# A change to a kernel

A Trainium2 kernel in raw Bass. Each change is traced through the code before it is run; then its result is given, and at the end why.

## The inputs

From the reference program:

~~~python
D_MODEL = 1024
BATCH = 1
SEQ = 512
DEPTH = 2
N_ATTN_HEADS = 4
QK_NOPE_DIM = 128
QK_ROPE_DIM = 64
QK_HEAD_DIM = QK_NOPE_DIM + QK_ROPE_DIM
V_HEAD_DIM = 128
Q_RANK = 256
KV_RANK = 128
ATTN_WIDTH = N_ATTN_HEADS * V_HEAD_DIM
ROPE_THETA = 10000.0
Q_BLOCK = 128
CONV_CH = 512
CONV_WIDTH = 31
CONV_PAD = CONV_WIDTH // 2
D_MIX = ATTN_WIDTH + CONV_CH
IN_WIDTH = Q_RANK + KV_RANK + QK_ROPE_DIM + 2 * CONV_CH
N_EXPERTS = 16
CAPACITY_FACTOR = 2
EXPERT_FF = 1024
N_MOD = 6
EPS = 1e-6
DEPTH_2 = 1
N_MEM = 256
CHUNK = 128
A_GROUPS = 8
A_WIDTH = 1024
A_GROUP_DIM = A_WIDTH // A_GROUPS
B_HEADS = 10
B_WIDTH = 1280
B_HEAD_DIM = B_WIDTH // B_HEADS
CONV_WIDTH_2 = 4
LRU_C = 8.0
C_HEADS = 4
C_HEAD_DIM = 256
C_WIDTH = C_HEADS * C_HEAD_DIM
N_BRANCH = 3
IN_WIDTH_2 = 2 * A_WIDTH + 2 * B_WIDTH + C_WIDTH + N_BRANCH * D_MODEL
SPLIT_POINTS = (A_WIDTH, 2 * A_WIDTH, 2 * A_WIDTH + B_WIDTH, 2 * A_WIDTH + 2 * B_WIDTH,
                2 * A_WIDTH + 2 * B_WIDTH + C_WIDTH)
def setup_inputs(seed=0):
    out = dict(first_inputs(seed))
    for name, value in second_inputs(seed + 1).items():
        if name != "x":
            out[name + "_2"] = value
    return out
def setup_inputs(seed=0):
    import zlib
    import numpy as np
    out = dict(_drawn_inputs(seed))
    spreads = {}
    factors = {'q_latent_g': 8.0,
     'kv_latent_g': 3.834,
     'q_head_g': 7.658,
     'k_head_g': 7.41,
     'conv_b': 5.205,
     'conv_norm_b': 8.0}
    for name, (base, spread) in spreads.items():
        noise = np.random.default_rng([zlib.crc32(name.encode()), seed]).standard_normal(out[name].shape)
        drawn = base * np.exp(spread * noise) if base else spread * noise
        out[name] = __import__('jax').numpy.asarray(drawn.astype(out[name].dtype))
    for name, factor in factors.items():
        out[name] = (out[name] * factor).astype(out[name].dtype)
    return out
~~~

## The kernel

This version passes the check below. Parts that the changes do not touch are left out, as marked.

~~~python
import math
from contextlib import ExitStack
import concourse.bass as bass
from concourse import mybir
F32 = mybir.dt.float32
I32 = mybir.dt.int32
ALU = mybir.AluOpType
ACT = mybir.ActivationFunctionType
AX_X = mybir.AxisListType.X
P = 128
D = 1024
KT = D // P
S = 512
# ... lines 14 to 20 left out
CT = CONV_CH // P
PAD = TAPS // 2
YW = S + 2 * PAD
EXPERTS, CAP = 16, 64
PAIRS = EXPERTS // 2
IN_ORDER = (0, 1, 2, 3, 4, 5, 8, 9, 10, 11, 6, 7)
# ... lines 27 to 115 left out
def load_mixer(sp, A, M, ahead):
    src = A["w_kv_2"][0].rearrange("(k p) n -> p k n", p=P)
    for i in range(SLOTS):
        sp.dma_start(first_mixer_chunk(M, i), src[:, :, 2 * P * i:2 * P * (i + 1)]).then_inc(ahead["slot_in"][i], 16)
# ... lines 120 to 126 left out
    for name in ("b_o_2", "ln_in_g_2", "ln_in_b_2", "ln_mem_g_2", "ln_mem_b_2", "ln1_g_2", "ln1_b_2", "ln2_g_2", "ln2_b_2"):
        src = A[name] if len(A[name].shape) == 1 else A[name].rearrange("a d -> (a d)")
        sp.dma_start(rows2[row:row + KT, :], src.rearrange("(k p) -> k p", p=P)).then_inc(ahead["rows_in2"], 16)
        row += KT
def prologue(nc, A, sem, M):
# ... lines 132 to 146 left out
    with nc.Block() as block:
# ... lines 148 to 190 left out
        def _(dve):
# ... lines 192 to 202 left out
            step(dve.tensor_scalar(turns, turns, ROUND, None, ALU.subtract))
            for part in (TWO_PI_A, TWO_PI_B, TWO_PI_C):
                step.settle()
                step(dve.scalar_tensor_tensor(ang, turns, -part, ang, ALU.mult, ALU.add))
# ... lines 207 to 220 left out
def layer(nc, A, sem, M, l, ahead):
# ... lines 222 to 329 left out
    with nc.Block() as block:
# ... lines 331 to 397 left out
        def _(pool):
# ... lines 399 to 405 left out
            def outputs_rest(n, first):
# ... lines 407 to 409 left out
                pool.tensor_tensor(ye_lo, ye, ye_hi.bitcast(F32), ALU.subtract).then_inc(ye_lo_ready, 1)
# ... lines 411 to 413 left out
            with pool.If(l > DEPTH - 2):
                pool.wait_ge(kv_split, 1)
                pool.tensor_tensor(kv_low, h_tok[:, 0:SLOT], kv_high.bitcast(F32), ALU.subtract)
                for kt in range(KT):
                    pool.wait_ge(memT_split, kt + 1)
                    pool.tensor_tensor(memT_low[:, kt, :], memT[:, kt, :], memT_high[:, kt, :].bitcast(F32), ALU.subtract)
# ... lines 420 to 781 left out
        def _(act):
# ... lines 783 to 788 left out
            def w_in_split_tile(at_tile):
                i, high = IN_ORDER[at_tile], w_in_high[at_tile % 3]
# ... lines 791 to 794 left out
                if i < IN_TILES - 1:
                    act.activation(high, w_in[i], ACT.Copy).then_inc(w_in_split, 1)
                else:
                    act.activation(high.rearrange("p k (a n) -> p k a n", a=2),
# ... lines 799 to 831 left out
            for i in range(10):
                act.wait_ge(qk_mm, i + 1)
                src = ps[:, i % 6, :]
                if i < 6 and i % 3 < 2:
                    h = 2 * (i // 3) + i % 3
                    act.activation(sqs[:, h, :], src, ACT.Square)
                    act.activation(qn[:, h, :], src, ACT.Identity, scale=vec[:, QHG:QHG + 1]).then_inc(qk_ev, 1)
                elif i < 6:
                    act.activation(sqs[:, 4 + i // 3, :], src, ACT.Square)
                    act.activation(qr[:, i // 3, :], src, ACT.Identity, scale=vec[:, QRG:QRG + 1]).then_inc(qk_ev, 1)
                else:
                    act.activation(sqs[:, i, :], src, ACT.Square)
                    act.activation(kn[:, i - 6, :], src, ACT.Identity, scale=vec[:, KHG:KHG + 1]).then_inc(qk_ev, 1)
# ... lines 845 to 954 left out
        def _(dve):
# ... lines 956 to 974 left out
            def convolve():
                last = [0] * CT
                for n, (c, t) in enumerate(tap_order()):
                    w, src = convw[:, t * CT + c:t * CT + c + 1], ypad[:, c, t:t + S]
                    if t == 0:
                        dve.wait_ge(dve_proj, c + 1)
                        op = dve.tensor_scalar(acc[:, c, :], src, w, vec[:, CB + c:CB + c + 1], ALU.mult, ALU.add)
                    else:
                        dve.wait_ge(conv_tap, last[c])
                        op = dve.scalar_tensor_tensor(acc[:, c, :], src, w, acc[:, c, :], ALU.mult, ALU.add)
# ... lines 985 to 987 left out
            def w_in_rest(at_tile):
# ... lines 989 to 993 left out
                high = w_in_high[at_tile % 3].bitcast(F32)
                if i < IN_TILES - 1:
                    dve.tensor_tensor(w_in_low[i], w_in[i], high, ALU.subtract).then_inc(w_in_ready, 1)
                else:
                    dve.wait_ge(proj, IN_ORDER.index(2 * CT) + 1)
                    dve.tensor_tensor(w_in_low[2 * CT].rearrange("p k (a n) -> p k a n", a=2), w_in[i].unsqueeze(2).to_broadcast([P, KT, 2, ROPE]),
                                      high.rearrange("p k (a n) -> p k a n", a=2), ALU.subtract).then_inc(w_in_ready, 1)
            for i in range(2):
                w_in_rest(i)
            for kt in range(KT):
                dve.wait_ge(h_split, kt + 1)
                dve.tensor_tensor(h_low[:, kt, :], hT[:, kt, :], h_high[:, kt, :].bitcast(F32), ALU.subtract).then_inc(h_low_ready, 1)
# ... lines 1006 to 1064 left out
            def mix_rest(n):
# ... lines 1066 to 1069 left out
                dve.tensor_tensor(mix_low[:, kt, :], mix[:, kt, :], mix_high[:, kt, :].bitcast(F32), ALU.subtract).then_inc(mix_ready, 1)
            for i in range(4 * HEADS + 1):
# ... lines 1072 to 1092 left out
                if 7 <= i < 7 + KT:
                    kt = i - 7
                    dve.wait_ge(w_out_split, kt + 1)
                    dve.tensor_tensor(w_out_low[:, kt, :], w_out[:, kt, :], w_out_high[kt].bitcast(F32), ALU.subtract).then_inc(w_out_ready, 1)
# ... lines 1097 to 1128 left out
            dve.tensor_tensor(lg[:], lg[:], mx[:, 0:TT].unsqueeze(2).to_broadcast([P, TT, EXPERTS]), ALU.subtract).then_inc(r_sub, 1)
# ... lines 1130 to 1136 left out
            for n in range(CAP // 8):
                src = work if n else ps[0:EXPERTS, 6, :]
                step.settle()
                step(dve.max(top8[:], src))
                step.settle()
                step(dve.match_replace(work, top8[:], src, -1.0))
# ... lines 1143 to 1189 left out
            with dve.If(l > DEPTH - 2):
# ... lines 1191 to 1201 left out
                for t in range(MT):
                    dve.tensor_scalar(mem_tok[:, t], mem_tok[:, t], mem_mv[:, 2 * t:2 * t + 1], mem_rstd[:, t:t + 1], ALU.subtract, ALU.mult).then_inc(mem_norm, 1)
            pair_of_experts(PAIRS - 1, False, True)
            add_pair(PAIRS - 1)
def memory(nc, ctx):
# ... lines 1207 to 1209 left out
    for name, shape in dict(xT=[P, KT, S], const=[P, C_ALL], ones=[P, P]).items():
        M[name] = ctx.enter_context(nc.sbuf_tensor(name, shape, F32))
    return M
def memory1(nc, ctx, M):
    M = dict(M)
    shared = dict(hy=[P, 2 * KT * S], h_tok=[P, TT * D], one_hot_T=[P, EXPERTS * S], ring=[P, 6 * TT * D])
    with ExitStack() as rounded:
        halves = dict(ring=[P, 3 * TT * D], ring2=[P, 3 * TT * D])
        for name, shape in {**shared, **halves}.items():
            M[name + "_r"] = rounded.enter_context(nc.sbuf_tensor(name + "_r", shape, FR))
    for name, shape in dict(
# ... lines 1221 to 1225 left out
    ).items():
        M[name] = ctx.enter_context(nc.sbuf_tensor(name, shape, F32))
# ... lines 1228 to 1240 left out
SLOTS, SLOT = 4, KT * 2 * P
# ... lines 1242 to 1249 left out
def second(nc, A, sem, M, ahead_of):
# ... lines 1251 to 1287 left out
    w_split, w_ready, x_split, x_ready, u_split, u_low_ready, ob_split, ob_low_ready, y_split, y_low_ready, x_whole = (
        sem(n) for n in ("w_split", "w_ready", "x_split", "x_ready", "u_split", "u_low_ready", "ob_split", "ob_low_ready", "y_split", "y_low_ready", "x_whole"))
# ... lines 1290 to 1309 left out
    def chunk(src, used, count):
        chunks.append(src)
        last_use.append((used, count))
    CH_H, CH_V, CH_U, CH_K = {}, {}, {}, {}
    for h in range(B_HEADS):
        if h < 2:
            for n in (range(KV_BEFORE), range(KV_BEFORE, 8))[h]:
                CH_K[n] = len(chunks)
                chunk(cols("w_kv_2", 2 * P * n), kv_mm, 2 * n + 2)
        CH_H[h] = len(chunks)
        chunk(two("w_in_2", Z_X, B_W, h * P), bz_mm, 2 * h + 2)
        if h in V_SLOTS:
            n = V_SLOTS.index(h)
            CH_V[n] = len(chunks)
            chunk(cols("w_in_2", Z_V + 2 * P * n), v_mm, TT * (n + 1))
        if h in U_SLOTS:
            n = U_SLOTS.index(h)
            CH_U[n] = len(chunks)
            chunk(cols("w_in_2", Z_U + 2 * P * n), u_mm, 2 * n + 2)
    CH_MA = len(chunks)
    for n in range(4):
        chunk(cols("w_in_2", Z_M + 2 * P * n), mz_mm, 2 * n + 2)
        chunk(cols("p_a_2", 2 * P * n), m_mm, 2 * n + 2)
    CH_MB = len(chunks)
    for n in range(4):
        chunk(cols("w_in_2", Z_M + D + 2 * P * n), mz_mm, KT + 2 * n + 2)
        for dt in (2 * n, 2 * n + 1):
            chunk(cols("p_b_2", P * dt, P), m_mm, KT + dt + 1)
    CH_Q = len(chunks)
    for n in range(4):
        chunk(cols("w_in_2", Z_Q + 2 * P * n), q_mm, 2 * n + 2)
    CH_ZC = len(chunks)
    for n in range(4):
        chunk(cols("w_in_2", Z_M + 2 * D + 2 * P * n), mz_mm, 2 * KT + 2 * n + 2)
    CH_PC = len(chunks)
    for n in range(4):
        chunk(cols("p_c_2", 2 * P * n), m_mm, 2 * KT + 2 * n + 2)
    CH_O = len(chunks)
    for n in range(4):
        chunk(cols("w_o_2", 2 * P * n), wo_mm, 2 * n + 2)
    CH_E = len(chunks)
    def slot_of(tensors, i):
        src = chunks[i]
        k, n = src.shape[1], math.prod(src.shape[2:])
        return tensors[i % SLOTS][:, 0:k * n].rearrange("p (k n) -> p k n", k=k)
    def high_of(i):
        if i > 0:
            return slot_of(w_high, i)
        return ahead_of["halves"][0].rearrange("p (k n) -> p k n", k=KT)
    def low_half(i):
        if i > 0:
            return slot_of(w_low, i)
        return ahead_of["halves"][1].rearrange("p (k n) -> p k n", k=KT)
    def landed_chunk(i):
        return ahead_of["chunk"][i] if i < SLOTS else slot_of(raw, i)
    sizes = [16 * (2 if len(src.shape) == 4 else 1) for src in chunks]
    def landed(i):
        return sum(sizes[i % SLOTS:i + 1:SLOTS])
    with nc.Block() as block:
        @block.sync
        def _(sp):
            for a in range(GROUPS_A // 2):
                sp.dma_start(w_s[:, a], A["w_s_2"][0, 2 * a:2 * a + 2].rearrange("g t s -> t g s")).then_inc(ws_in, 16)
            sp.dma_start(w_a, A["w_a_2"][0].rearrange("h i j -> i h j")).then_inc(wab_in, 16)
            sp.dma_start(w_x, A["w_x_2"][0].rearrange("h i j -> i h j")).then_inc(wab_in, 16)
            for i, src in enumerate(chunks):
                if i < SLOTS:
                    continue
                if i == CH_ZC:
                    sp.wait_ge(m_mm, 2 * KT)
                    sp.wait_ge(kv_out, 16)
                    sp.dma_start(v[:], A["mem_kv"]).then_inc(kv_back, 16)
                sp.wait_ge(*last_use[i - SLOTS])
                dst = slot_of(raw, i)
                if len(src.shape) == 3:
                    sp.dma_start(dst, src).then_inc(slot_in[i % SLOTS], 16)
                else:
                    for a in range(2):
                        sp.dma_start(dst[:, :, a * P:(a + 1) * P], src[:, :, a, :]).then_inc(slot_in[i % SLOTS], 16)
                if i == CH_K[7] + SLOTS:
                    sp.wait_ge(kv_ready, 16)
                    sp.dma_start(A["mem_kv"], kv_whole).then_inc(kv_out, 16)
        @block.gpsimd
        def _(pool):
            for i in range(2):
                zero = pool.memset(xpad[i][:, 0:TAPS_B - 1], 0.0)
# ... lines 1396 to 1402 stand in the diff
                low(i, slot_of(w_low, i), landed_chunk(i), slot_of(w_high, i))
            pool.wait_ge(kv_mm, 16)
            for dst, src in ((bv_row, A["b_in_2"][:, Z_V:Z_V + A_W]), (lvg_row, A["ln_v_g_2"]), (lvb_row, A["ln_v_b_2"]),
                             (bs_row, A["b_s_2"].rearrange("a g t -> a (g t)"))):
                pool.dma_start(dst, src.to_broadcast([P, D])).then_inc(bc_in, 16)
            pool.wait_ge(ws_kept, 2)
            pool.affine_select(out=wT[:], in_=wT[:], compare_op=ALU.is_ge, fill=0.0, base=0, pattern=[[0, GROUPS_A], [1, P]], channel_multiplier=-1).then_inc(wT_ready, 1)
            pool.wait_ge(w_ready, CH_MA - 1)
            for i in range(CH_MA, CH_E):
                low(i, slot_of(w_low, i), landed_chunk(i), slot_of(w_high, i))
        @block.tensor
        def _(pe):
            def passes(out, terms, ready=None):
                for n, (s_high, s_low, m_high, m_low) in enumerate(terms):
                    if ready is not None:
                        pe.wait_ge(ready[0], ready[1] + (n + 1))
                    pe.matmul(out, s_high, m_high, start=(n == 0), stop=False)
                    pe.matmul(out, s_high, m_low, start=False, stop=False)
                    mm = pe.matmul(out, s_low, m_high, start=False, stop=(n == len(terms) - 1))
                return mm
            def feature_tile(bank, i, n, high, low, ready=None):
                pe.wait_ge(w_ready, i)
                h, l, tile = slot_of(w_high, i), slot_of(w_low, i), slice(n * P, (n + 1) * P)
                return passes(ps[:, bank, :], [(h[:, k, tile], l[:, k, tile], high[k], low[k]) for k in range(chunks[i].shape[1])], ready)
            def tiles(x):
                return [x[:, k, :] for k in range(x.shape[1])]
            def z_tile(bank, i, n, ready=None):
                return feature_tile(bank, i, n, tiles(x_high), tiles(x_low), ready)
            def turn_vectors():
                pe.wait_ge(rows_in2, 16 * 15)
                pe.transpose(ps[:, 6, 0:NV1], rows1[0:NV1, :], ident[0:NV1, 0:NV1]).then_inc(rows_turned, 1)
                pe.transpose(ps[:, 7, 0:NV2 - NV1], rows2[0:NV2 - NV1, :], ident[0:NV2 - NV1, 0:NV2 - NV1]).then_inc(rows_turned, 1)
            def norm_sum(x, kt):
                return pe.matmul(ps[:, 0, :], ones[:], x[:, kt, :], start=(kt == 0), stop=(kt == KT - 1))
            def kv_tile(i):
                if i >= 4:
                    pe.wait_ge(kv_ready, i - 3 if i < 2 * KV_BEFORE else i - 1)
                bank = 2 + i % 4 if i < 2 * KV_BEFORE else 4 + i % 2
                c = CH_K[i // 2]
                if c >= 1:
                    pe.wait_ge(w_ready, c)
                h, l, half = high_of(c), low_half(c), slice((i % 2) * P, (i % 2 + 1) * P)
                if i < KT:
                    mm = passes(ps[:, bank, 0:MEM], [(h[:, k, half], l[:, k, half], memT_high[:, k, :], memT_low[:, k, :]) for k in range(KT)])
                else:
                    mm = passes(ps[:, bank, 0:2 * P], [(memT_high[:, k, half], memT_low[:, k, half], h[:, k, :], l[:, k, :]) for k in range(KT)])
                mm.then_inc(kv_mm, 1)
            pe.wait_ge(mean_kept, 1)
            for g in range(TT):
                first = ident[:, GROUP * g:GROUP * g + 1].to_broadcast([P, P])
                mm = pe.matmul(ps[:, 0, g * P:(g + 1) * P], first, tmp[:, 5, 0:P], start=True, stop=True)
            mm.then_inc(mean_bc, 1)
            turn_vectors()
            for i in range(3):
                kv_tile(i)
            for kt in range(KT):
                pe.wait_ge(l_sq, kt + 1)
                for g in range(TT):
                    mm = pe.matmul(ps[GROUP * g:GROUP * (g + 1), 1, 0:P], ones[:, 0:GROUP], x_sq[:, kt, g * P:(g + 1) * P], start=(kt == 0), stop=(kt == KT - 1))
            mm.then_inc(l_ss, 1)
            kv_tile(3)
            pe.wait_ge(l_inv, 1)
            pe.wait_ge(l_dev, KT)
            for g in range(TT):
                first = ident[:, GROUP * g:GROUP * g + 1].to_broadcast([P, P])
                mm = pe.matmul(ps[:, 0, g * P:(g + 1) * P], first, tmp[:, 4, 0:P], start=True, stop=True)
            mm.then_inc(l_bc, 1)
            for i in range(4, 2 * KV_BEFORE):
                kv_tile(i)
            pe.wait_ge(vec2_ready, 2)
            def head_tile(h, part):
                i = 2 * h + part
                if i < 4:
                    pe.wait_ge(kv_ready, 16)
                else:
                    pe.wait_ge(bz_ev, i - 3)
                z_tile(2 + i % 4, CH_H[h], part).then_inc(bz_mm, 1)
            def first_head():
                pe.wait_ge(kv_ready, 2 * KV_BEFORE - 2)
                pe.wait_ge(w_ready, CH_H[0])
                high, low = slot_of(w_high, CH_H[0]), slot_of(w_low, CH_H[0])
                for k in range(KT):
                    pe.wait_ge(x_ready, k + 1)
                    for part in range(2):
                        tile = slice(part * P, (part + 1) * P)
                        pe.matmul(ps[:, 2 + part, :], high[:, k, tile], x_high[:, k, :], start=(k == 0), stop=False)
                        pe.matmul(ps[:, 2 + part, :], high[:, k, tile], x_low[:, k, :], start=False, stop=False)
                        mm = pe.matmul(ps[:, 2 + part, :], low[:, k, tile], x_high[:, k, :], start=False, stop=(k == KT - 1))
# ... lines 1491 to 1498 left out
            def v_tiles(n):
                pe.wait_ge(w_ready, CH_V[n])
# ... lines 1501 to 1506 left out
            def u_tiles(n):
                for part in range(2):
                    i = 2 * n + part
# ... lines 1510 to 1513 left out
                    z_tile(i % 2, CH_U[n], part).then_inc(u_mm, 1)
# ... lines 1515 to 1633 left out
        def _(act):
# ... lines 1635 to 1706 left out
            for h in range(B_HEADS):
# ... lines 1708 to 1738 left out
                if h - 1 in V_SLOTS:
                    n = V_SLOTS.index(h - 1)
                    for t in range(TT):
                        act.wait_ge(v_biased, TT * n + t + 1)
                        part = v3[:, t, n * 2 * P:(n + 1) * 2 * P]
                        act.activation(part, part, ACT.Gelu_apprx_tanh).then_inc(v_gelu, 1)
# ... lines 1745 to 1758 left out
            def merge_gate(n, src):
                if n >= 2:
                    act.wait_ge(m_y, n - 1)
                act.activation(gate_sg[n % 2], src, ACT.Sigmoid, bias=col(V_BIN + Z_M // P + n)).then_inc(m_sg, 1)
# ... lines 1763 to 1827 left out
        def _(dve):
# ... lines 1829 to 1842 left out
            def low_of(n):
                dve.wait_ge(w_split, n)
                dve.tensor_tensor(slot_of(w_low, n), landed_chunk(n), slot_of(w_high, n).bitcast(F32), ALU.subtract).then_inc(w_ready, 1)
            dve.tensor_scalar(tmp[:, 5, 0:P], ps[:, X_SUM, 0:P], 1.0 / D, None, ALU.mult).then_inc(mean_kept, 1)
            dve.wait_ge(mean_bc, 1)
            for kt in range(KT):
                dve.tensor_tensor(xT[:, kt, :], xT[:, kt, :], ps[:, 0, :], ALU.subtract).then_inc(l_dev, 1)
# ... lines 1850 to 1853 left out
            for n in range(KT + 3):
# ... lines 1855 to 1860 left out
                dve.tensor_tensor(x_low[:, kt, :], xT[:, kt, :], x_high[:, kt, :].bitcast(F32), ALU.subtract).then_inc(x_ready, 1)
# ... lines 1862 to 1889 left out
            def head_conv(h):
# ... lines 1891 to 1893 left out
                x, src = xc[h % 2], xpad[h % 2]
                for t in range(TAPS_B):
                    w = col(V_CW + t * B_HEADS + h)
                    if t == 0:
                        step(dve.tensor_scalar(x, src[:, 0:S], w, col(V_CB + h), ALU.mult, ALU.add))
                    else:
                        step.settle()
                        op = dve.scalar_tensor_tensor(x, src[:, t:t + S], w, x, ALU.mult, ALU.add)
# ... lines 1902 to 1925 left out
            def v_norm(t):
                step(dve.scalar_tensor_tensor(v3[:, t], v3[:, t], small[:, 8 + 2 * t:9 + 2 * t], lvg_row, ALU.subtract, ALU.mult))
# ... lines 1928 to 1937 left out
            def u_rest(k):
                dve.wait_ge(u_split, k + 1)
                dve.tensor_tensor(u_low[:, k, :], u[:, k, :], act_high[:, k, :].bitcast(F32), ALU.subtract).then_inc(u_low_ready, 1)
            dve.wait_ge(w_ready, KV_BEFORE - 1)
# ... lines 1942 to 1996 left out
            def merge(branch):
                for dt in range(KT):
# ... lines 1999 to 2002 left out
                    if branch == 0:
                        dve.tensor_tensor(y[:, dt, :], sg, out, ALU.mult).then_inc(m_y, 1)
                        if dt >= 3:
                            for h in (2 * (dt - 3), 2 * (dt - 3) + 1):
                                dve.wait_ge(ob_split, h + 1)
                                dve.tensor_tensor(ob_low[:, h, :], ob[:, h, :], ob_high[h].bitcast(F32), ALU.subtract).then_inc(ob_low_ready, 1)
# ... lines 2009 to 2014 left out
            def whole_rest(kt):
                dve.wait_ge(y_split, kt + 1)
                dve.tensor_tensor(y_low[:, kt, :], y[:, kt, :], y_high[:, kt, :].bitcast(F32), ALU.subtract).then_inc(y_low_ready, 1)
            merge(0)
            merge(1)
            def oc_rest(h):
                dve.wait_ge(oc_ready, h + 1)
                for k in (2 * h, 2 * h + 1):
                    dve.tensor_tensor(u_low[:, k, :], u[:, k, :], act_high[:, k, :].bitcast(F32), ALU.subtract).then_inc(u_low_ready, 1)
# ... lines 2024 to 2054 left out
RING = 7
# ... lines 2056 to 2070 left out
def sparse(nc, A, sem, M):
# ... lines 2072 to 2075 left out
    raw, low, high = ([M[name][:, i * SLOT:(i + 1) * SLOT] for i in range(RING)] for name in ("ring3", "ring3_r", "ring3_high"))
# ... lines 2077 to 2108 left out
    chunk_used, w_split, w_ready = sem("chunk_used3"), sem("w_split3"), sem("w_ready3")
# ... lines 2110 to 2124 left out
    with nc.Block() as block:
        @block.sync
        def _(sp):
# ... lines 2128 to 2135 left out
            for q, (kind, n) in enumerate(order):
# ... lines 2137 to 2142 left out
                if kind == "down":
                    src = A["w_down_2"][0, expert].rearrange("e (k p) n -> p (e k) n", p=P)
                    sp.dma_start(down_view(raw, n), src).then_inc(slot_in[q % RING], 16)
                else:
                    k0 = 0 if kind == "up0" else 4
                    src = A["w_up_2"][0, expert].rearrange("e (k p) n -> p (e k) n", p=P)
                    sp.dma_start(up_view(raw, kind, n), src[:, k0:k0 + 4]).then_inc(slot_in[q % RING], 16)
# ... lines 2150 to 2180 left out
        def _(pe):
# ... lines 2182 to 2241 left out
            def up(n, half):
                i, kind = n // PER_GROUP, f"up{half}"
                pe.wait_ge(w_ready, split_no[kind, n])
# ... lines 2245 to 2248 left out
                h, l = up_view(high, kind, n), up_view(low, kind, n)
# ... lines 2250 to 2263 left out
            def down(n):
# ... lines 2265 to 2268 left out
                if is_split("down", n):
                    pe.wait_ge(w_ready, split_no["down", n])
                    pe.wait_ge(hidT_low, sum(is_split("down", m) for m in range(n + 1)))
                    h, l = down_view(high, n), down_view(low, n)
# ... lines 2273 to 2297 left out
        def _(act):
# ... lines 2299 to 2327 left out
            def split(kind, n):
                act.wait_ge(*landed(kind, n))
                q = place[kind, n] % RING
                act.activation(high[q], raw[q], ACT.Copy).then_inc(w_split, 1)
# ... lines 2332 to 2363 left out
        def _(dve):
# ... lines 2365 to 2389 left out
            dve.tensor_tensor(ex, gl[:, :, 0:4], wide(top), ALU.subtract).then_inc(g_sub, 1)
# ... lines 2391 to 2396 left out
            dve.tensor_tensor(inner, inner, wide(top), ALU.subtract).then_inc(e_sub, 1)
# ... lines 2398 to 2407 left out
            op(dve.tensor_tensor(toff, tend, tiles, ALU.subtract))
# ... lines 2409 to 2437 left out
            def split_rest(kind, n):
# ... lines 2439 to 2441 left out
                dve.tensor_tensor(low[q], raw[q], high[q].bitcast(F32), ALU.subtract).then_inc(w_ready, 1)
            def tokens_rest(i):
                for half in range(2):
                    dve.wait_ge(xh_ready, 2 * i + half + 1)
                    ks = slice(4 * half, 4 * half + 4)
                    dve.tensor_tensor(xl[i % 2][:, ks, :], ps[:, 6 + half, :].rearrange("p (k n) -> p k n", k=4), xh[i % 2][:, ks, :].bitcast(F32), ALU.subtract).then_inc(xl_ready, 1)
# ... lines 2448 to 2461 left out
            def finish_y(i):
# ... lines 2463 to 2465 left out
                op(dve.scalar_tensor_tensor(yt[i % 2], yt[i % 2], V["mv"][:, 0:1], gain_row, ALU.subtract, ALU.mult))
# ... lines 2467 to 2476 left out
            for n in range(UNITS + 2):
# ... lines 2478 to 2489 left out
                if 1 <= n <= UNITS and is_split("down", n - 1):
                    dve.wait_ge(hidT_ready, n)
                    dve.tensor_tensor(hTl[(n - 1) % 2], ps[:, 4 + (n - 1) % 2, 0:2 * P].rearrange("p (k n) -> p k n", k=2), hTh[(n - 1) % 2].bitcast(F32), ALU.subtract).then_inc(hidT_low, 1)
# ... lines 2493 to 2499 left out
def memory3(nc, ctx, M):
    M = dict(M)
    shared = dict(ring3=[P, RING * SLOT])
    with ExitStack() as rounded:
        for name, shape in shared.items():
            M[name + "_r"] = rounded.enter_context(nc.sbuf_tensor(name + "_r", shape, FR))
    for name, shape in shared.items():
        M[name] = ctx.enter_context(nc.sbuf_tensor(name, shape, F32))
    for name, shape in dict(ring3_high=[P, RING * SLOT], xg_high=[P, 2, KT, P], xg_low=[P, 2, KT, P], hidT_high=[P, 2, 2, P], hidT_low=[P, 2, 2, P]).items():
        M[name] = ctx.enter_context(nc.sbuf_tensor(name, shape, FR))
    for name, shape in dict(xtok=[P, TT, D], route=[P, sum(ROUTE.values())], w_r2=[P, KT, GROUP], xg=[P, 2, D], yt=[P, 2, D], sg3=[P, 2, FF2],
                            hid3=[P, 2, FF2], hidT=[P, 2, 2, P], rows3=[P, 2 * D]).items():
        M[name] = ctx.enter_context(nc.sbuf_tensor(name, shape, F32))
    M["route_i"] = ctx.enter_context(nc.sbuf_tensor("route_i", [P, 3 * TILES], I32))
    return M
def memory2(nc, ctx, M):
    M = dict(M)
    shared = dict(u=[P, KT, S], y=[P, KT, S], raw=[P, SLOTS * SLOT], wT=[P, GROUPS_A, P], ob=[P, B_HEADS, S], v=[P, TT * D], tmp=[P, 8 * S + 2 * (S + TAPS_B - 1)])
    with ExitStack() as rounded:
        for name, shape in shared.items():
            M[name + "_r"] = rounded.enter_context(nc.sbuf_tensor(name + "_r", shape, FR))
    for name, shape in shared.items():
        M[name] = ctx.enter_context(nc.sbuf_tensor(name, shape, F32))
    for name, shape in dict(w_high=[P, SLOTS * SLOT], x_high=[P, KT, S], act_high=[P, KT, S]).items():
        M[name] = ctx.enter_context(nc.sbuf_tensor(name, shape, FR))
    for name, shape in dict(lru=[P, 6, B_HEADS], small=[P, 112], vec2=[P, NV2]).items():
        M[name] = ctx.enter_context(nc.sbuf_tensor(name, shape, F32))
# ... lines 2527 to 2554 left out
def constants():
    import numpy as np
    c = np.zeros((P, C_ALL), np.float32)
    part = np.arange(P)
# ... lines 2559 to 2563 left out
    c[:, C_SLOT:C_SLOT + P] = part % CAP + 1
    c[:, C_PSLOT] = part % CAP + 1
    freq = np.float32(1.0) / np.float32(10000.0) ** (np.arange(0, ROPE, 2, dtype=np.float32) / np.float32(ROPE))
    c[:, C_PAIR + GROUP // 2:C_PAIR + GROUP] = 1.0
    c[:, C_FREQ] = freq[part % half]
    c[:, C_EPS6], c[:, C_EPS5] = EPS, 1e-5
    return c
def kernel(**inputs):
# ... lines 2572 to 2577 left out
    for name, value in [*inputs.items(), ("const", constants())]:
        a = _np.ascontiguousarray(value)
        arrays[f"in_{name}"] = a
        A[name] = nc.dram_tensor(f"in_{name}", a.shape, _mybir.dt.from_np(a.dtype), kind="ExternalInput").ap()
# ... lines 2582 to 2587 left out
~~~

## The check

Each version is built for the chip and then run in the instruction-level simulator with its race detector on. The run must end, and the outputs must be finite and agree with the reference within bounds. A version can fail by a data race, a semaphore race, a deadlock, NaN or inf, wrong values, a read of memory that it has not written, or a refusal by the build. The simulator fills memory that was never written with NaN and refuses most reads of bytes that still belong to an earlier tile.

## Change 1, to the kernel above

~~~diff
--- before.py
+++ after.py
@@ -1396,7 +1396,9 @@
             zero.then_inc(pads_zero, 1)
             def low(i, dst, src, high):
                 pool.wait_ge(w_split, i)
-                pool.tensor_tensor(dst, src, high.bitcast(F32), ALU.subtract).then_inc(w_ready, 1)
+                for a in range(0, dst.shape[1], 2):
+                    part = pool.tensor_tensor(dst[:, a:a + 2], src[:, a:a + 2], high[:, a:a + 2].bitcast(F32), ALU.subtract)
+                part.then_inc(w_ready, 1)
             for i in range(1, KV_BEFORE):
                 if i >= 2:
                     pool.wait_ge(w_ready, i - 1)
~~~

### Trace

1. The diff has one hunk, in `low` of `second`'s Pool block. One `tensor_tensor` over the whole `[P, k, n]` chunk becomes a loop over `range(0, dst.shape[1], 2)`, each trip covering two k rows. Only the last instruction carries `w_ready` +1. Buffers touched: `w_low` and `w_high` slots, and the raw slot or `ahead_of["chunk"]`. No bank, tag or allocation changes.

2. Do the slices cover the whole chunk? `slot_of` gives `[P, k, n]` with `k = src.shape[1]`. For `w_kv_2`, `w_in_2`, `p_a_2`, `p_c_2` and `w_o_2`, k = 8, so a = 0, 2, 4, 6: rows 0-1, 2-3, 4-5, 6-7. For `p_b_2` the depth is `B_WIDTH` = 1280, so k = 10, n = 128 and a = 0, 2, 4, 6, 8; the last trip covers rows 8-9. Both counts are even, so nothing runs past the chunk and no row is skipped. `part` is always bound.

3. Are the three operands of equal shape after slicing? For i >= SLOTS, source and destination both come from `slot_of`. For i = 1 to 3 the source is `ahead_of["chunk"][i]`. Its construction is left out, but `first_mixer_chunk(M, i)` receives `src[:, :, 2 * P * i:2 * P * (i + 1)]`, a `[P, 8, 256]` view, and the old instruction paired it with a `[P, 8, 256]` destination. A slice on axis 1 gives `[P, 2, 256]` on all three. Slicing before `bitcast(F32)` keeps 4-byte elements, the same form as `act_high[:, k, :].bitcast(F32)`.

4. Are the operands legal? All are in SBUF with 4-byte elements, and the slices start at multiples of 2n elements. Dim 0 remains the partition step. Pool touches no PSUM here.

5. Do semaphore counts move? Chunk 1 still adds 1 to `w_ready`, chunk 2 adds 1, and the final chunk `CH_E - 1` adds 1. `pool.wait_ge(w_ready, i - 1)` at i = 2 needs 1, supplied by chunk 1's last part. `pe.wait_ge(w_ready, i)` in `feature_tile` keeps its meaning. Incrementing on all four parts would have let PE in early; the `then_inc` sits outside the loop, so that does not occur.

6. Can `w_ready` rise while an earlier part is still writing? For chunk 1, the parts on rows 0-1, 2-3 and 4-5 carry no increment, and PE reads all eight rows after one wait. The Trainium skill's GPSIMD page warns that consecutive Pool instructions are no barrier between Q7 cores: core 3 may be in part 4 while core 5 is in part 2. The same page says the signal of an instruction needs all eight cores, with writes drained. The TensorE page calls GPSIMD per-Q7 strict FIFO. Core 5 therefore signals part 4 only after its own part 2, so the last part's signal covers every part on every core.

7. Does the checker's view agree? The printed lines just before do the same: `zero = pool.memset(xpad[i][:, 0:TAPS_B - 1], 0.0)` runs for i = 0 and 1, then `zero.then_inc(pads_zero, 1)` marks only the second. Both pads are handed to another engine by that single increment, so the last-increment form on this queue is one that the checker orders. The consumer's wait is in left-out lines.

8. Do the parts need waits among themselves? Part a writes rows a and a+1 of `w_low` and reads the same rows of raw and `w_high`. No part reads what another writes, so the cross-core warning has nothing to act on.

9. Is slot reuse still guarded? For i = CH_MA, raw slot i%4 is refilled only after `sp.wait_ge(*last_use[...])`, a PE count for the chunk whose matmuls waited on `w_ready`. That follows all parts by step 6. `w_low` slot i%4 was last read by chunk i-4; `pool.wait_ge(w_split, i)` stands before the first part, so it covers every part as it covered the single one. The ACT lines behind `w_split` are left out and unchanged.

10. Could a hang arise? No wait is added. The DVE hand-over at `KV_BEFORE - 1` and Pool's wait at `CH_MA - 1` still receive one increment per chunk. More Pool instructions cost only time.

11. Weighing: the arithmetic is the same subtraction on a partition of the same elements. The riskiest new access is the unmarked write of rows 0-1 read by PE, closed by `part.then_inc(w_ready, 1)` on a queue that is FIFO in each core. No fault was found; the forecast is that the version passes.

Verdict before the run: it passes the check (chance of passing: 93 in 100).

### Result

The version passed the check. It also gave the right result on a Trainium2 chip.

## Why change 1 passed

A near version read memory that it had not written, or went out of bounds:

~~~text
RuntimeError: Attempt to read data for sbuf tensor raw_r (id: 36) accessed memory that's potentially conflicting with
  - raw (line 2524, 
~~~

From that version to this one:

~~~diff
--- before.py
+++ after.py
@@ -1397,5 +1397,5 @@
             def low(i, dst, src, high):
                 pool.wait_ge(w_split, i)
-                for a in range(0, KT, 2):
+                for a in range(0, dst.shape[1], 2):
                     part = pool.tensor_tensor(dst[:, a:a + 2], src[:, a:a + 2], high[:, a:a + 2].bitcast(F32), ALU.subtract)
                 part.then_inc(w_ready, 1)
~~~

The place most easily broken is the row count. Pool handles `range(CH_MA, CH_E)`, which includes eight `cols("p_b_2", P * dt, P)` chunks. With `B_WIDTH` = 1280 they have k = 10 rows of 128, while the others have 8. `range(0, dst.shape[1], 2)` gives a = 0, 2, 4, 6, 8 there and reaches rows 8-9. The near version's `range(0, KT, 2)`, with `KT` = 8, stops after rows 6-7, yet `feature_tile` takes `range(chunks[i].shape[1])`.

The message names `raw_r` against `raw`, and `memory2` allocates both names from `shared`. So `w_low` is likely the `raw_r` view of raw's bytes, its binding being left out. Rows 8-9 would then still be raw's when PE reads them, likely in a `p_b_2` tile. On a chip PE would take the whole weight for its low half, giving wrong values (not run).

The single increment also holds: each Q7 starts an instruction only after it finishes its share of the one before, and an instruction completes only when all eight cores have their writes drained (the Trainium skill, "GPSIMD Engine Reference"). The deciding rule, that all rows read must be written, comes from the code; the message confirms it.

The trace in hindsight. The forecast was right. Step 2 decided it: it recounted k = 10 for `p_b_2` and found the last trip at rows 8-9, exactly the rows the near version drops. Step 6 settled the increment. Steps 8 and 9 treat raw and `w_low` as separate memory; the message indicates they share bytes. From chunk `SLOTS` on, each part then subtracts in place on its own rows, after `pool.wait_ge(w_split, i)`, so the conclusions stand; the earlier chunks read `ahead_of["chunk"]`. Steps 3, 7 and 9 leaned on left-out lines: the ahead chunks' views, the reader of `pads_zero`, and ACT's split. The passing run settles the doubt over the last-part increment for the checker, and the correct chip result is consistent with it.

To carry over. When one instruction over a tile is split into a loop of slices, check that the bound follows each tile's own shape, including the odd one out, because in-place buffers keep the old data in any row skipped. Check also that the one increment left sits on the last slice of a queue whose completion order a skill page supports.
